# A change to a kernel

A Trainium2 kernel in raw Bass. Each change is traced through the code before it is run; then its result is given, and at the end why.

## The inputs

From the reference program:

~~~python
D_MODEL = 1024
BATCH = 1
SEQ = 256
DEPTH = 1
N_HEADS = 8
QK_NOPE_DIM = 64
QK_ROPE_DIM = 32
V_HEAD_DIM = 64
Q_LORA_RANK = 256
KV_LORA_RANK = 256
ROPE_THETA = 10000.0
ATTN_WIDTH = N_HEADS * V_HEAD_DIM
Q_BLOCK = 128
FOURIER_GROUPS = 8
FOURIER_GROUP_DIM = 64
FOURIER_WIDTH = FOURIER_GROUPS * FOURIER_GROUP_DIM
N_BRANCHES = 2
N_EXPERT_GROUPS = 4
EXPERTS_PER_GROUP = 8
N_EXPERTS = N_EXPERT_GROUPS * EXPERTS_PER_GROUP
TOP_K_INNER = 2
D_EXPERT = 256
N_ADA = 6
EPS = 1e-6
IN_SIZES = (Q_LORA_RANK, KV_LORA_RANK, QK_ROPE_DIM, FOURIER_WIDTH, N_BRANCHES * D_MODEL)
IN_SPLITS = tuple(int(v) for v in np.cumsum(IN_SIZES)[:-1])
IN_COLS = int(sum(IN_SIZES))
DEPTH_2 = 2
GRID_W = 64
CTX_LEN = 256
HEAD_DIM = 64
NA_HEADS = D_MODEL // 2 // HEAD_DIM
NA_WIN_ROWS = 8
NA_WIN_COLS = 16
DIFF_HEAD_DIM = 64
DIFF_V_DIM = 2 * DIFF_HEAD_DIM
DIFF_HEADS = D_MODEL // 2 // DIFF_V_DIM
NA_WIDTH = NA_HEADS * HEAD_DIM
DIFF_QK_WIDTH = DIFF_HEADS * 2 * DIFF_HEAD_DIM
N_MOD = 9
def setup_inputs(seed=0):
    out = dict(first_inputs(seed))
    for name, value in second_inputs(seed + 1).items():
        if name != "x":
            out[name + "_2"] = value
    return out
def setup_inputs(seed=0):
    import zlib
    import numpy as np
    out = dict(_drawn_inputs(seed))
    spreads = {}
    factors = {'g_norm_mix': 8.0,
     'g_q_lat': 8.0,
     'g_kv_lat': 8.0,
     'b_gates': 8.0,
     'g_norm_ffn': 2.821,
     'b_router_group': 6.133,
     'b_router_expert': 8.0,
     'na_rpb_2': 6.134}
    for name, (base, spread) in spreads.items():
        noise = np.random.default_rng([zlib.crc32(name.encode()), seed]).standard_normal(out[name].shape)
        drawn = base * np.exp(spread * noise) if base else spread * noise
        out[name] = __import__('jax').numpy.asarray(drawn.astype(out[name].dtype))
    for name, factor in factors.items():
        out[name] = (out[name] * factor).astype(out[name].dtype)
    return out
~~~

## The kernel

This version passes the check below. Parts that the changes do not touch are left out, as marked.

~~~python
import concourse.bass as bass
from concourse import mybir
from contextlib import ExitStack
import numpy as np
P = 128
D = 1024
KD = D // P
S = 256
TB = S // P
EPS = 1e-6
H1, NOPE, ROPE, VD = 8, 64, 32, 64
QKD = NOPE + ROPE
# ... lines 13 to 19 left out
NA_H, DF_H, HD = 8, 4, 64
NKT = 2 * TB
# ... lines 22 to 52 left out
MOD_AT, _n = {}, 0
for _name, _c in (("first", 8), ("gates", 13), ("moe", 25), ("ctx_ff", FF_UNITS), ("ff00", FF_UNITS),
                  ("mixer", 5), ("ff01", FF_UNITS), ("ff10", FF_UNITS), ("cin", 6), ("ff11", 3)):
    MOD_AT[_name] = _n
# ... lines 57 to 74 left out
def build(nc, pages, mpages, acts, vecs, mbias, small):
# ... lines 76 to 78 left out
    with ctx:
# ... lines 80 to 82 left out
        def sem(name):
            if name not in sems:
                sems[name] = ctx.enter_context(nc.semaphore(name))
            return sems[name]
# ... lines 87 to 101 left out
        XR = sb("XR", [P, KD, S])
# ... lines 103 to 131 left out
        ST = sb("ST", [P, 32])
# ... lines 133 to 154 left out
        V1 = reg(8448, TB, H1 * VD)
# ... lines 156 to 158 left out
        PT1 = XR[:, 4:8, :].rearrange("p (a b) t -> p a b t", a=2)
# ... lines 160 to 202 left out
        QA = reg(0, 4, S)
        KA = reg(1024, 4, 2 * S)
        VA = reg(3072, NKT, 512)
        P2 = reg(5120, 2, 2, 512)
        PROBA = reg(5120, 4, 512)
        PROBD = [P2[:, 0], P2[:, 1], CTf[:, 0:1024].rearrange("p (m t) -> p m t", m=2)]
        PT2 = reg(7168, 2, NKT, S)
# ... lines 210 to 250 left out
        s_modp = sem("mod_product")
        s_tile = sem("tile_done")
        s_fa = sem("act_read_tile")
        s_fd = sem("dve_read_tile")
        s_modev = sem("mod_taken")
# ... lines 256 to 271 left out
        tiles, order = {}, []
        freed = {"act": 0, "dve": 0}
        done = [0]
        def tile(name, n, banks, reader, page=None, own=None, free=None):
            for i in range(n):
                ends = page(i) if callable(page) else None if page is None else page + i
                if own is not None:
                    ready = own
                elif ends is None:
                    done[0] += 1
                    ready = (s_tile, done[0])
                else:
                    ready = (s_page, ends + 1)
                if free is not None:
                    rel = free(i)
                else:
                    freed[reader] += 1
                    rel = ({"act": s_fa, "dve": s_fd}[reader], freed[reader])
                b = banks[i % len(banks)]
                tiles[name, i] = (b, ready, rel)
                order.append((name, i))
# ... lines 293 to 315 left out
        turned(3)
        for q in range(2):
            tile(f"g{q}", 1, ((5, 2)[q],), "act", G_AT[q])
        for h in range(H1 + 3):
            if h == 2:
# ... lines 321 to 331 stand in the diff
            tile(f"g{q}", 1, ((1, 0)[(q - 3) % 2],), "act", G_AT[q])
        for half in range(2):
            for kind in range(2):
                for q in (2 * half, 2 * half + 1):
                    tile(f"br{'af'[kind]}{q}", 1, ((2, 3), (4, 5))[kind][q % 2:q % 2 + 1], "dve",
# ... lines 337 to 347 left out
        sums("acc_00", PA["ff00"] + FF_UNITS * UNIT_PAGES - 1)
        tile("kac0", 1, (4,), "act")
        tile("ss6", 1, (MISC,), "act")
        tile("kac1", 1, (5,), "act")
        tile("kax", 2, (0, 1), "act", page=PA["proj_a"])
# ... lines 353 to 369 stand in the diff
            tile(f"kb{'xc'[c]}{i}", 1, (((2, 3), (0, 1))[i][c],), ("dve", "act")[c], page=PA["proj_b"] + 2 + i if c else None)
        for q in range(2):
            tile(f"qb{q}", 1, (q,), "dve", PA["proj_b"] + q)
        turned2(0), key2(0, 0), turned2(1), key2(0, 1), key2(1, 0), turned2(2), key2(1, 1), turned2(3)
        tile("vb0", 2, (0, 1), "dve", page=lambda j: PA["proj_b"] + 4)
# ... lines 375 to 387 left out
        tile("sssub", 2, (0, 1), None, own=None, free=lambda i: (sem("sub_norm"), i + 1))
# ... lines 389 to 402 left out
        prev_free, last = {}, {}
        for key in order:
            b, _, rel = tiles[key]
            prev_free[key] = last.get(b)
            last[b] = rel
        def bank(name, i=0):
            return PS[tiles[name, i][0]]
        def opened(pe, name, i=0):
            if prev_free[name, i] is not None:
                pe.wait_ge(*prev_free[name, i])
            return bank(name, i)
        def filled(eng, name, i=0):
            eng.wait_ge(*tiles[name, i][1])
            return bank(name, i)
# ... lines 417 to 557 left out
            def link(ins):
                chain[0] += 1
                ins.then_inc(sem("pool_chain"), 1)
                pool.wait_ge(sem("pool_chain"), chain[0])
# ... lines 562 to 618 left out
        def _(pe):
# ... lines 620 to 633 left out
            def mod_product(m, i=0, nv=1):
                pe.wait_ge(s_macc, i * 2 + (m + 1))
                if m:
                    pe.wait_ge(s_modev, i * 2 + m)
# ... lines 638 to 643 left out
            def norm_chunk(n, c):
# ... lines 645 to 648 left out
                if c == NCH - 1:
                    last.then_inc(s_tile, 1)
# ... lines 651 to 660 left out
            def tile_page(ps, x, w, high, low):
                for k in range(KD):
# ... lines 663 to 668 left out
                    for h in range(2):
                        last = mm(ps[:, h * S:(h + 1) * S], w(0, k, h), x[1][:, k, :], start=False, stop=(k == KD - 1),
                                  skip_group_check=True)
# ... lines 672 to 685 left out
            def ff_pass(name, norm_of, between=()):
# ... lines 687 to 694 left out
                def unit(u, i, vectors):
# ... lines 696 to 709 left out
                    if vectors:
                        for at_unit, ss in MID_NORM[name]:
                            if u >= at_unit:
                                pe.wait_ge(*tiles[ss, 0][2])
# ... lines 714 to 721 left out
                    for j in range(2):
                        pe.wait_ge(s_hid, i * 4 + (2 * U + j + 3))
                        for b in range(KD):
                            last = down(b, j)
                            if u == n - 1 and j == 1 and b % 2 and b < KD - 1:
                                last.then_inc(s_tile, 1)
# ... lines 728 to 748 left out
            def row_turn(j):
                pe.wait_ge(sem("row_copied") if j < 3 else sem("last_row_copied"), j + 1 if j < 3 else 1)
                for b in range(2):
                    c = S + 2 * BY_PE[j] + b
                    last = mm(PS[MODB][:, c:c + 1], ROWS[j][:, b * P:(b + 1) * P], ONES[0:1, 0:1], start=True, stop=True,
                              skip_group_check=True)
                return last
            def column_sum(j):
                pe.wait_ge(sem("first_summed"), j + 1)
                for b in range(2):
                    c = S + 2 * BY_DVE[j] + b
                    mm(PS[MODB][:, c:c + 1], MACC[:, j // 2, j % 2, b * P:(b + 1) * P], ONES[:, 0:1], start=True, stop=True,
                       skip_group_check=True)
# ... lines 762 to 784 left out
            last.then_inc(s_tile, 1)
# ... lines 786 to 790 left out
            last.then_inc(s_tile, 1)
# ... lines 792 to 796 left out
            mm(ps[NOPE:QKD, 0:S], ROTA[NOPE:QKD, NOPE:QKD], KS[NOPE:QKD, :], start=True, stop=True).then_inc(s_tile, 1)
            def gate(q):
                linear(G_AT[q], opened(pe, f"g{q}"), Y)
            def up_query(t):
# ... lines 801 to 806 left out
                last.then_inc(s_tile if t < 3 else s_page, 1)
            def up_key(t):
# ... lines 809 to 814 left out
                last.then_inc(s_tile if t < 1 else s_page, 1)
            def turn_query(t):
                ps = opened(pe, f"rot{t}")
                pe.wait_ge(sem("q_sin"), t + 1)
                mm(ps[NOPE:QKD, :], ROTA[NOPE:QKD, NOPE:QKD], QS[NOPE:QKD, 2 * t:2 * t + 2, :].rearrange("p a t -> p (a t)"),
                   start=True, stop=True).then_inc(s_tile, 1)
# ... lines 821 to 831 left out
            w = shaped([a[:, 0:KL * H1 * VD] for a in arrived(UP_AT["uv"])], "p (k n) -> p k n", k=KL)
            for t in range(TB):
# ... lines 834 to 837 left out
                last.then_inc(s_tile if t < TB - 1 else s_page, 1)
# ... lines 839 to 843 left out
            def scores1(h):
# ... lines 845 to 847 left out
                for qb in range(TB):
                    last = mm(ps[:, qb * S:(qb + 1) * S], QK[:, h, qb * P:(qb + 1) * P], KH[:, h, :],
                              start=True, stop=True)
                last.then_inc(s_tile, 1)
            def turn1(h):
                ps = opened(pe, f"pt{h}")
                pe.wait_ge(sem("pn1"), h + 1)
                for kb in range(TB):
                    for qb in range(TB):
# ... lines 857 to 872 stand in the diff
                    for t in range(4):
                        tb, fp = t // 2, t % 2
                        ps = opened(pe, "fd", t)
                        for q in range(2):
                            last = mm(ps[:, q * S:(q + 1) * S], FT[:, 2 * fp + q, tb * P:(tb + 1) * P],
                                      DFTD[:].rearrange("p c n -> p (c n)"), start=True, stop=True)
# ... lines 879 to 890 stand in the diff
            for t in range(2):
                ps = opened(pe, "fs", t)
                for q in range(2):
                    ft = 2 * t + q
                    for c in range(4):
                        last = mm(ps[:, q * S:(q + 1) * S], U2[:, c // 2, c % 2, ft * P:(ft + 1) * P],
                                  DFTS[:, c // 2, c % 2, :], start=(c == 0), stop=(c == 3))
                last.then_inc(s_tile, 1)
# ... lines 899 to 901 left out
            for half in range(2):
                for kind, x in ((0, [a[:, 0:4, :] for a in YC]), (1, [a[:, 4:8, :] for a in YC])):
                    if half == 0:
                        pe.wait_ge(*((sem("at_done"), 4), (sem("fo_done"), 2))[kind])
                    for q in (2 * half, 2 * half + 1):
                        ps = opened(pe, f"br{'af'[kind]}{q}")
                        last = linear(BR_AT + 2 * half + kind, ps, x, k_tiles=4, wcol=512, off=(q % 2) * S, inc=(q % 2 == 1))
                        if q % 2 == 0:
                            last.then_inc(s_tile, 1)
# ... lines 911 to 926 left out
            def logits():
                ps = opened(pe, "rt")
                for k in range(KD):
                    pe.wait_ge(s_yf, KD + k + 1)
                    last = mm(ps[0:NG + NEXP, 0:S], WRT[:, k, :], XS[:, k, :], start=(k == 0), stop=(k == KD - 1),
                              skip_group_check=True)
                last.then_inc(s_tile, 1)
            def turn_logits():
# ... lines 935 to 938 left out
                last.then_inc(s_tile, 1)
# ... lines 940 to 944 left out
            def ranks():
# ... lines 946 to 948 left out
                mm(ps[:, 0:2 * NG], TRI, OH.rearrange("p t g -> p (t g)"), start=True, stop=False, skip_group_check=True)
                mm(ps[:, NG:2 * NG], ONES[:], OH[:, 0, :], start=False, stop=True, skip_group_check=True)
                mm(ps[:, 2 * NG:3 * NG], ONES[:], OH[:, 0, :], start=True, stop=False, skip_group_check=True)
                mm(ps[:, 2 * NG:3 * NG], ONES[:], OH[:, 1, :], start=False, stop=True, skip_group_check=True)\
                    .then_inc(sem("ranked"), 1)
            def gather(j, r):
# ... lines 955 to 963 left out
                for k in range(4):
                    for t in range(TB):
                        last = mm(ps[:, k * P:(k + 1) * P], YT[:, t, (4 * r + k) * P:(4 * r + k + 1) * P], EM[j % 2][:, t, :],
                                  start=(t == 0), stop=(t == TB - 1), skip_group_check=True)
                last.then_inc(s_gat, 1)
            def aux(j):
# ... lines 970 to 978 left out
                for t in range(TB):
                    last = mm(ps[:, S:S + NE8], EM[j % 2][:, t, :], CW8[:, t, :], start=(t == 0), stop=(t == TB - 1),
                              skip_group_check=True)
                last.then_inc(s_aux, 1)
            def to_tokens(ps, slots, r):
                for b in range(2):
                    k = 2 * r + b
                    for j in slots:
                        for part in OS[j]:
                            last = mm(ps[:, b * S:(b + 1) * S], part[:, k * P:(k + 1) * P], ET[:, j % 3, :],
                                      start=(j == slots[0] and part is OS[j][0]), stop=(j == slots[-1] and part is OS[j][1]),
                                      skip_group_check=True)
# ... lines 991 to 999 left out
            def last_scatter():
                for r in range(4):
                    if r % 2 == 0:
                        pe.wait_ge(s_osl, 2 * (GSLOTS - 1) + r // 2 + 1)
                    to_tokens(opened(pe, "acc_moe", r), (GSLOTS - 1,), r).then_inc(s_tile, 1)
            def gate_up(t, half):
# ... lines 1006 to 1023 left out
                for k in range(KD):
# ... lines 1025 to 1027 left out
                    for part in range(2):
                        last = mm(out[:, part, :], x[0][:, k, :], low_of(u, part, k), start=False, stop=(k == KD - 1),
                                  skip_group_check=True)
# ... lines 1031 to 1047 left out
            def turn_hid(t):
# ... lines 1049 to 1052 left out
                if t in MOD_JOBS and t <= 15:
                    pe.wait_ge(s_modev, MOD_AT["moe"] + MOD_JOBS.index(t))
# ... lines 1055 to 1057 left out
            def down(t):
# ... lines 1059 to 1066 left out
                if u in SPLIT_DOWN:
# ... lines 1068 to 1070 left out
                    for j in range(2):
                        for n in range(2):
                            o, cols = PS[out_banks(slot_j)[n]][:, :], slice(n * 512, (n + 1) * 512)
                            mm(o, HTH[:, j, :], wh[j][:, cols], start=False, stop=False, skip_group_check=True)
                            mm(o, HTL[:, j, :], wh[j][:, cols], start=False, stop=False, skip_group_check=True)
                            last = mm(o, HTH[:, j, :], wl[j][:, cols], start=False, stop=(u % NE8 == NE8 - 1 and j == 1),
                                      skip_group_check=True)
# ... lines 1078 to 1080 left out
                for j in range(2):
                    for n in range(2):
                        last = mm(PS[out_banks(slot_j)[n]][:, :], HTT[:, j, :], w[:, j * D + n * 512:j * D + n * 512 + 512],
                                  start=(u % NE8 == 0 and j == 0), stop=(u % NE8 == NE8 - 1 and j == 1), skip_group_check=True)
# ... lines 1085 to 1127 left out
            def mid_norm(name, u, n):
                pe.wait_ge(s_modev, MOD_AT[name] + u - 1)
# ... lines 1130 to 1132 left out
            mod_product(MOD_AT["mixer"] - 1)
            linear(PA["proj_a"], opened(pe, "kac0"), YC, inc=False, ready=lambda k: y_ready(5, k)).then_inc(s_tile, 1)
            norm(6)
            linear(PA["proj_a"] + 1, opened(pe, "kac1"), YC, inc=False).then_inc(s_tile, 1)
# ... lines 1137 to 1148 left out
            mod_product(MOD_AT["mixer"])
            for q in range(2):
                linear(QA_AT[q], opened(pe, "qa", q), Y)
            mod_product(MOD_AT["mixer"] + 1)
            value(VA_AT[1], opened(pe, "va1x"), Y, s_tile)
            def turn2(name, semn, a, src):
                ps = opened(pe, name)
                pe.wait_ge(sem(semn), a + 1)
                for kt in range(NKT):
                    last = nc.tensor.transpose(ps[:, kt * P:(kt + 1) * P], src[:, kt * P:(kt + 1) * P], IDENT[:])
# ... lines 1159 to 1191 stand in the diff
                for q in range(2):
                    last = mm(ps[:, q * S:(q + 1) * S], ROTB[:], BS[:, t, q, :], start=True, stop=True)
                last.then_inc(s_tile, 1)
            def key2(i, c):
                last = linear(PA["proj_b"] + 2 + i, opened(pe, f"kb{'xc'[c]}{i}"), (Y, YC)[c], inc=(c == 1))
                if c == 0:
                    last.then_inc(s_tile, 1)
            pe.wait_ge(sem("in_mid"), 16 * N_MID)
            for q in range(2):
                linear(PA["proj_b"] + q, opened(pe, f"qb{q}"), Y)
# ... lines 1202 to 1209 left out
            mod_product(MOD_AT["mixer"] + 2)
            value(PA["proj_b"] + 4, opened(pe, "vb0", 0), Y, None)
            value(PA["proj_b"] + 4, opened(pe, "vb0", 1), YC, s_page)
            value(PA["proj_b"] + 5, opened(pe, "vb1x"), Y, s_tile)
            mod_product(MOD_AT["mixer"] + 3)
            def subnorm_sum(t):
                ps = opened(pe, "sssub", t)
                pe.wait_ge(sem("sub_sq"), t + 1)
                for c in range(4):
                    last = mm(ps[:, c:c + 1], XR[:, 2 * t + c // TB, c % TB * P:(c % TB + 1) * P], ONES[:, 0:1],
                              start=True, stop=True, skip_group_check=True)
                last.then_inc(s_tile, 1)
            for a in range(DF_N + 3):
                if a < DF_N:
                    h, qb = a // TB, a % TB
                    if a == 0:
                        pe.wait_ge(sem("rope2"), 1)
                        pe.wait_ge(s_fa, tiles["kbc1", 0][2][1])
                    for mp in range(2):
                        o = HD * mp
                        ps = opened(pe, f"sd{2 * a + mp}")
                        mm(ps[:, :], QA[o:o + HD, h, qb * P:(qb + 1) * P], KA[o:o + HD, h, :],
                           start=True, stop=True).then_inc(s_tile, 1)
                if a == 1:
                    value(PA["proj_b"] + 5, opened(pe, "vb1c"), YC, s_page)
                if 2 <= a < DF_N + 2:
                    turn2(f"ptd{a - 2}", "pn3", a - 2, PROBD[(a - 2) % 3][:, 0, :])
                if a >= 3:
                    b = a - 3
                    h, qb = b // TB, b % TB
                    if qb == 1:
                        if h == 0:
                            pe.wait_ge(s_fd, tiles["vb1c", 0][2][1])
                        ps = opened(pe, f"od{h}")
                        pe.wait_ge(sem("pt3"), b + 1)
                        for kt in range(NKT):
                            last = mm(ps[:, 0:S], VA[:, kt, h * P:(h + 1) * P], PT2[:, h % 2, kt, :],
                                      start=(kt == 0), stop=(kt == NKT - 1))
                        last.then_inc(s_tile, 1)
                if a == DF_N + 2:
                    subnorm_sum(0)
            def subnorm_spread(t):
                pe.wait_ge(sem("sub_diagonal"), t + 1)
                mm(bank("sssub", t)[:, :], ONES[:], RT[:], start=True, stop=True, skip_group_check=True)\
                    .then_inc(sem("sub_spread"), 1)
            def out_half(q, half):
                w = shaped(arrived(PA["aout"] + q), "p (k n) -> p k n", k=KD)
                ps = opened(pe, "aout", q) if half == 0 else bank("aout", q)
# ... lines 1258 to 1309 left out
        def _(act):
            f = nc.scalar.activation
            chain = [0]
            def link(ins):
                chain[0] += 1
                ins.then_inc(s_ac, 1)
                act.wait_ge(s_ac, chain[0])
# ... lines 1317 to 1322 left out
            def norm_squares(n, source=None, page=None):
# ... lines 1324 to 1327 left out
                for c in range(NCH):
                    if source is not None:
                        act.wait_ge(s_fd, tiles[source, c][2][1])
# ... lines 1331 to 1349 left out
            def split(p, i=0):
# ... lines 1351 to 1353 left out
                f(WH[:, p % SLOTS, :], raw[:, p % SLOTS, :], ACT.Copy).then_inc(s_hi, 1)
# ... lines 1355 to 1378 left out
            def soft_exp(out, ps, bias, total):
                return f(out, ps, ACT.Exp, bias=bias, accum_out=total)
# ... lines 1381 to 1389 left out
            def row_copy(j):
                act.wait_ge(sem("row_summed"), j + 1)
                f(ROWS[j], PS[1 + j][0:1, 0:FU], ACT.Copy).then_inc(sem("row_copied"), 1)
# ... lines 1393 to 1403 left out
            ps = filled(act, "q")
            f(XR[:, 0:KL, :], ps[:, :].rearrange("p (a t) -> p a t", a=2), ACT.Square).then_inc(sem("lat_sq"), 1)
            after(PA["win_q"])
            ps = filled(act, "kv")
            f(XR[:, KL:2 * KL, :], ps[:, :].rearrange("p (a t) -> p a t", a=2), ACT.Square).then_inc(sem("lat_sq"), 1)
            ps = filled(act, "sslat")
# ... lines 1410 to 1415 left out
            def gates(qs):
                for q in qs:
                    ps = filled(act, f"g{q}")
# ... lines 1419 to 1425 left out
            def exp1(h):
                act.wait_ge(sem("mx1"), h + 1)
                ps = bank(f"s{h}")
                for qb in range(TB):
                    c = 4 * (h % 2) + qb
                    last = soft_exp(PROB1[h % 3][:, qb, :], ps[:, qb * S:(qb + 1) * S], ST[:, c:c + 1], ST[:, c + 2:c + 3])
                last.then_inc(sem("exp1"), 1)
            def copy1(h):
# ... lines 1434 to 1443 stand in the diff
            for q in range(4):
                after(BR_AT + q)
            norm(1, "wout", PA["wout"])
            after(PA["wout"] + 3)
            def state_norm():
                norm_result(3)
                norm_squares(4)
            def expert_split(u, part):
# ... lines 1452 to 1454 left out
                f(PAIRH[u % 2][:, part, :], expert_raw(u, part), ACT.Copy).then_inc(s_mhi, 1)
            def gathered_hi(j, r):
                act.wait_ge(s_gat, 2 * j + r + 1)
                ps = PS[gather_bank(j, r)]
                f(XGH[j][:, 4 * r:4 * r + 4, :], ps[:, :].rearrange("p (k n) -> p k n", k=4), ACT.Copy).then_inc(s_xh, 1)
            def hid_copy(t):
# ... lines 1461 to 1463 left out
                f(HTH if t in SPLIT_JOBS else HTT, PS[TURN][:, 0:2 * P].rearrange("p (j n) -> p j n", j=2), ACT.Copy)\
                    .then_inc(s_ght, 1)
            def down_split(u):
# ... lines 1467 to 1469 left out
                for j in range(2):
                    last = f(down_high(u)[j], down_page(u)[:, j * D:(j + 1) * D], ACT.Copy)
                last.then_inc(sem("expert_down_high"), 1)
            def out_copy(j):
# ... lines 1474 to 1476 left out
                for n in range(2):
                    f(OS[j][0][:, n * 512:(n + 1) * 512], PS[out_banks(j)[n]][:, :], ACT.Copy).then_inc(s_os, 1)
            for a in range(4):
                act.wait_ge(sem("tokens_turned"), a + 1)
                f(YT[:, a // 2, (a % 2) * 512:(a % 2) * 512 + 512], PS[1 + a][:, :], ACT.Copy).then_inc(sem("tokens_copied"), 1)
# ... lines 1482 to 1484 left out
            def split_halves(part):
                act.wait_ge(*expert_in(0, part))
                for half in range(2):
                    cols = slice(half * PAGE // 2, (half + 1) * PAGE // 2)
                    f(PAIRH[0][:, part, cols], expert_raw(0, part)[:, cols], ACT.Copy)\
# ... lines 1490 to 1549 left out
            def queries(base):
                for q in range(2):
                    free(f(QA[:, 2 * q:2 * q + 2, :], two(filled(act, "qa", q)), ACT.Copy, scale=HD ** -0.5), "qa", q)
                    after(base + q)
            def key_half(nm, i, q, c):
                free(f(KA[:, 2 * q:2 * q + 2, c * S:(c + 1) * S], two(filled(act, nm, i)), ACT.Copy), nm, i)
            key_half("kac0", 0, 0, 1)
            norm_result(6)
            key_half("kac1", 0, 1, 1)
            for q in range(2):
                key_half("kax", q, q, 0)
                after(PA["proj_a"] + q)
            after(VA_AT[0])
# ... lines 1563 to 1580 stand in the diff
            for q in range(2):
                key_half(f"kbc{q}", 0, q, 1)
                after(PA["proj_b"] + 2 + q)
            def sub_squares(t):
                act.wait_ge(s_fd, tiles[f"od{2 * t + 1}", 0][2][1])
                if t == 0:
                    act.wait_ge(sem("na_split"), 1)
                f(XR[:, 2 * t:2 * t + 2, :], MG[:, 2 * t:2 * t + 2, :], ACT.Square).then_inc(sem("sub_sq"), 1)
            def sub_root(t):
                f(ST[:, 16 + 4 * t:20 + 4 * t], filled(act, "sssub", t)[:, 0:4], ACT.Sqrt, bias=EPSC[:, 0:1], scale=1.0 / P)\
                    .then_inc(sem("sub_root"), 1)
            after(PA["proj_b"] + 4)
            for a in range(DF_N + 2):
                if a < DF_N:
                    for mp in range(2):
                        act.wait_ge(sem("mx3"), 2 * a + mp + 1)
                        c = 4 * (a % 2) + mp
                        soft_exp(PROBD[a % 3][:, mp, :], bank(f"sd{2 * a + mp}")[:, :], ST[:, c:c + 1], ST[:, c + 2:c + 3])\
                            .then_inc(sem("exp3"), 1)
                if a >= 2:
                    b = a - 2
                    ps = filled(act, f"ptd{b}")
                    h, qb = b // TB, b % TB
                    f(PT2[:, h % 2, :, qb * P:(qb + 1) * P], ps[:, :].rearrange("p (a t) -> p a t", a=NKT), ACT.Copy)\
# ... lines 1605 to 1619 left out
            for q in range(4):
                free(f(CG[:, 2 * q:2 * q + 2, :], two(filled(act, f"cg{q}")), ACT.Copy), f"cg{q}")
# ... lines 1622 to 1634 left out
        def _(dve):
            v = nc.vector
            chain = [0]
            def link(ins):
                chain[0] += 1
                ins.then_inc(s_dc, 1)
                dve.wait_ge(s_dc, chain[0])
            def free(ins, name, i=0):
                assert tiles[name, i][2][0] == s_fd
                ins.then_inc(s_fd, 1)
# ... lines 1645 to 1667 left out
            def mod_take(m, i=0, nv=1):
# ... lines 1669 to 1671 left out
                v.tensor_tensor(cols(MODT), mod_bank(m, i)[:, S:S + 4].rearrange("p (b v) -> p b v", v=2)[:, :, 0:nv], cols(MB),
                                ALU.add).then_inc(s_modev, 1)
# ... lines 1674 to 1676 left out
            def norm_coef(n):
                dve.wait_ge(*tiles[f"ss{n}", 0][2])
                v.reciprocal(RT[:, 0:S], RT[:, 0:S]).then_inc(s_ri, 1)
# ... lines 1680 to 1779 left out
            v.memset(ST[:, 26:27], 0.0).then_inc(s_macc, len(FIRST))
# ... lines 1781 to 1784 left out
            v.tensor_tensor(MODT[:, 0:16, 0], PS[MODB][:, S:S + 16], MB[:, 0:16, 0], ALU.add).then_inc(s_modev, len(FIRST))
            dve.wait_ge(s_modev, MOD_AT["gates"])
# ... lines 1787 to 1793 left out
            dve.wait_ge(*tiles["kr", 0][2])
            v.memset(ST[:, 28:29], 0.0).then_inc(sem("kr_sin"), 1)
            dve.wait_ge(*tiles["sslat", 0][2])
# ... lines 1797 to 1825 left out
            def turned(t):
                ps, k = filled(dve, f"rot{t}"), slice(2 * t, 2 * t + 2)
                dve.wait_ge(*tiles[f"qh{t}", 0][2])
# ... lines 1829 to 1845 left out
            dve.wait_ge(*tiles["rotk", 0][2])
# ... lines 1847 to 1849 left out
            dve.wait_ge(*tiles["rot3", 0][2])
            v.memset(ST[:, 31:32], 0.0).then_inc(sem("rope1"), 1)
            mod_step(10, (0,))
            mod_step(11, (0,))
            def max1(h):
                ps = filled(dve, f"s{h}")
                c = 4 * (h % 2)
                v.tensor_reduce(ST[:, c:c + 2], two(ps), AX.X, ALU.max, negate=True).then_inc(sem("mx1"), 1)
# ... lines 1858 to 1864 left out
            for h in range(H1 + 4):
# ... lines 1866 to 1881 left out
                if h >= 4:
                    if (h - 4) % 2 == 1:
                        pr = (h - 4) // 2
                        free(split(filled(dve, f"o{pr}")[:, 0:S], OPERANDS["yc"], pr), f"o{pr}")
            dve.wait_ge(s_fd, tiles["o3", 0][2][1])
            v.memset(ST[:, 31:32], 0.0).then_inc(sem("at_done"), 4)
# ... lines 1888 to 1890 left out
            dve.wait_ge(*tiles["fs", 1][2])
            v.memset(ST[:, 30:31], 0.0).then_inc(sem("fo_done"), 2)
# ... lines 1893 to 1898 left out
            dve.wait_ge(s_fa, tiles["g7", 0][2][1])
            dve.wait_ge(s_modev, 12)
# ... lines 1901 to 1917 left out
            dve.wait_ge(s_modev, MOD_AT["moe"] - 1)
# ... lines 1919 to 1936 left out
            dve.wait_ge(*tiles["rtt", 0][2])
# ... lines 1938 to 2066 left out
            for t in range(NJOB):
# ... lines 2068 to 2095 left out
                if j > 1 and 1 <= e <= 4:
                    if e == 1 and j == 2:
                        dve.wait_ge(s_modev, (ADA + 48) // 2)
# ... lines 2099 to 2122 left out
            mod_take(MOD_AT["mixer"] - 1)
            norm(6)
            dve.wait_ge(sem("in_mid"), 16 * N_MID)
            for h in range(NA_H):
                last = v.tensor_tensor(bias_of(h), bias_of(h), MASK[:].unsqueeze(1).broadcast_to([P, 6, GRID]), ALU.add)
            link(last)
            def take_value(name, i, q, c):
                free(v.tensor_copy(VA[:, 2 * c:2 * c + 2, q * S:(q + 1) * S], two(filled(dve, name, i))), name, i)
            mod_sum(MOD_AT["mixer"], (1,))
            take_value("va0", 0, 0, 0)
            take_value("va0", 1, 0, 1)
# ... lines 2134 to 2162 stand in the diff
                ps, scale = filled(dve, name), HD ** -0.5 if t < 2 else 1.0
                x = QA[:, 2 * t:2 * t + 2, :] if t < 2 else KA[:, 2 * (t - 2):2 * (t - 2) + 2, 0:S]
                v.scalar_tensor_tensor(out=BS[:, t, :, :], in0=two(ps), scalar=scale, in1=CSB[:, 1:2, :].broadcast_to([P, 2, S]),
                                       op0=ALU.mult, op1=ALU.mult).then_inc(sem("b_sin"), 1)
                free(v.scalar_tensor_tensor(out=x, in0=two(ps), scalar=scale, in1=CSB[:, 0:1, :].broadcast_to([P, 2, S]),
                                            op0=ALU.mult, op1=ALU.mult), name)
                dve.wait_ge(*tiles[name, 0][2])
            def turned2(t):
                ps = filled(dve, f"rotb{t}")
                x = QA[:, 2 * t:2 * t + 2, :] if t < 2 else KA[:, 2 * (t - 2):2 * (t - 2) + 2, 0:S]
# ... lines 2173 to 2178 left out
            mod_sum(MOD_AT["mixer"] + 2, (1,))
# ... lines 2180 to 2182 left out
            dve.wait_ge(*tiles["rotb3", 0][2])
            v.memset(ST[:, 31:32], 0.0).then_inc(sem("rope2"), 1)
            mod_step(MOD_AT["mixer"] + 3)
            take_value("vb0", 0, 0, 0)
            take_value("vb0", 1, 0, 1)
            mod_take(MOD_AT["mixer"] + 3)
            take_value("vb1x", 0, 1, 0)
            def maxd(a):
                for mp in range(2):
                    ps = filled(dve, f"sd{2 * a + mp}")
                    c = 4 * (a % 2) + mp
                    v.tensor_reduce(ST[:, c:c + 1], ps[:, :], AX.X, ALU.max, negate=True).then_inc(sem("mx3"), 1)
            def normd(a):
                c = 4 * (a % 2)
                dve.wait_ge(sem("exp3"), 2 * a + 2)
                link(v.reciprocal(ST[:, c + 2:c + 4], ST[:, c + 2:c + 4]))
                prob = PROBD[a % 3]
                link(v.tensor_scalar(prob[:, 1, :], prob[:, 1, :], ST[:, c + 3:c + 4], LAMT[:, 4:5], ALU.mult, ALU.mult))
                v.scalar_tensor_tensor(out=prob[:, 0, :], in0=prob[:, 0, :], scalar=ST[:, c + 2:c + 3],
                                       in1=prob[:, 1, :], op0=ALU.mult, op1=ALU.subtract)\
                    .then_inc(sem("pn3"), 1)
            for a in range(DF_N + 4):
# ... lines 2205 to 2208 left out
                if a == 1:
                    split(XR[:, 0:4, :], OPERANDS["y"], slice(0, 4)).then_inc(sem("na_split"), 1)
                    take_value("vb1c", 0, 1, 1)
                if a >= 4 and (a - 4) % 2 == 1:
                    h = (a - 4) // 2
                    free(v.tensor_copy(MG[:, h, :], filled(dve, f"od{h}")[:, 0:S]), f"od{h}")
            for t in range(2):
                k, root = slice(2 * t, 2 * t + 2), ST[:, 16 + 4 * t:20 + 4 * t]
                dve.wait_ge(sem("sub_root"), t + 1)
                link(v.reciprocal(root, root))
# ... lines 2219 to 2224 left out
                link(v.scalar_tensor_tensor(out=MG[:, k, :], in0=MG[:, k, :], scalar=LAMT[:, 5:6], in1=two(bank("sssub", t)),
                                            op0=ALU.mult, op1=ALU.mult))
                split(MG[:, k, :], OPERANDS["y"], slice(4 + 2 * t, 6 + 2 * t)).then_inc(sem("sub_norm"), 1)
            dve.wait_ge(*tiles["od3", 0][2])
            residual("aout", (HT, modcol(MOD0 + 40)))
            norm(7)
            mod_sum(MOD_AT["mixer"] + 4, (1,))
# ... lines 2232 to 2250 left out
            for q in range(4):
                ps = filled(dve, f"ch{q}")
                dve.wait_ge(*tiles[f"cg{q}", 0][2])
                free(v.tensor_tensor(UU[:, 2 * q:2 * q + 2, 1:S + 1], two(ps), CG[:, 2 * q:2 * q + 2, :], ALU.mult), f"ch{q}")
                dve.wait_ge(*tiles[f"ch{q}", 0][2])
# ... lines 2256 to 2389 left out
~~~

## The check

Each version is built for the chip and then run in the instruction-level simulator with its race detector on. The run must end, and the outputs must be finite and agree with the reference within bounds. A version can fail by a data race, a semaphore race, a deadlock, NaN or inf, wrong values, a read of memory that it has not written, or a refusal by the build. The simulator fills memory that was never written with NaN and refuses most reads of bytes that still belong to an earlier tile.

## Change 1, to the kernel above

~~~diff
--- before.py
+++ after.py
@@ -321,11 +321,11 @@
                 tile("fd", 4, (3, 4, 5, 2), "dve")
             if h < H1:
                 tile(f"s{h}", 1, ((0, 1)[h % 2],), None, free=lambda i, h=h: (sem("exp1"), h + 1))
+            if h >= 4 and h % 2 == 0:
+                tile(f"o{(h - 4) // 2}", 1, ((3, 7)[((h - 4) // 2) % 2],), "dve",
+                     own=(sem("o1_done"), (h - 4) // 2 + 1))
             if 2 <= h < H1 + 2:
                 tile(f"pt{h - 2}", 1, ((2, 5)[h % 2],), None, free=lambda i, h=h: (sem("pt1"), h - 1))
-            if h >= 3 and (h - 3) % 2 == 0:
-                tile(f"o{(h - 3) // 2}", 1, ((3, 7)[((h - 3) // 2) % 2],), "dve",
-                     own=(sem("o1_done"), (h - 3) // 2 + 1))
         tile("g2", 1, (0,), "act", G_AT[2])
         tile("fs", 2, (2, 3), "dve")
         for q in range(3, 8):
@@ -353,17 +353,22 @@
         tile("va0", 2, (2, 3), "dve", page=lambda j: VA_AT[0])
         tile("qa", 2, (0, 1), "act", page=lambda q: QA_AT[q])
         tile("va1x", 1, (4,), "dve")
-        NA_N = NA_H * TB
+        NA_PAIRS = NA_H // 2
+        NA_N = NA_PAIRS * TB
         for a in range(NA_N + 3):
             if a < NA_N:
-                tile(f"sa{a}", 1, ((0, 1, 7)[a % 3],), None, free=lambda i, a=a: (sem("exp2"), a + 1))
+                for side in range(2):
+                    tile(f"sa{2 * a + side}", 1, (((0, 1), (7, 6))[a % 2][side],), None,
+                         free=lambda i, a=a, side=side: (sem("exp2"), 2 * a + side + 1))
             if a == 1:
                 tile("va1c", 1, (5,), "dve", VA_AT[1])
+            if a >= 4 and a % 2 == 0:
+                tile(f"oa{(a - 4) // 2}", 1, ((4, 5)[((a - 4) // 2) % 2],), "dve",
+                     own=(sem("oa_done"), (a - 4) // 2 + 1))
             if 2 <= a < NA_N + 2:
-                tile(f"pta{a - 2}", 1, ((2, 3)[a % 2],), None, free=lambda i, a=a: (sem("pt2"), a - 1))
-            if a >= 3 and (a - 3) % 4 == 1:
-                tile(f"oa{(a - 3) // 4}", 1, ((4, 5)[((a - 3) // 4) % 2],), "dve",
-                     own=(sem("oa_done"), (a - 3) // 4 + 1))
+                for side in range(2):
+                    tile(f"pta{2 * (a - 2) + side}", 1, ((2, 3)[side],), None,
+                         free=lambda i, a=a, side=side: (sem("pt2"), 2 * (a - 2) + side + 1))
         def turned2(t):
             tile(f"rotb{t}", 1, ((4, 5)[t % 2],), "dve")
         def key2(i, c):
@@ -857,16 +862,15 @@
                         last = nc.tensor.transpose(ps[:, kb * S + qb * P:kb * S + (qb + 1) * P],
                                                    PROB1[h % 3][:, qb, kb * P:(kb + 1) * P], IDENT[:])
                 last.then_inc(s_tile, 1)
-            def pv1(h):
-                if h % 2 == 0:
-                    opened(pe, f"o{h // 2}")
-                ps = bank(f"o{h // 2}")
-                pe.wait_ge(sem("pt1"), h + 1)
-                o = VD * (h % 2)
+            def pv1(pair):
+                ps = opened(pe, f"o{pair}")
+                pe.wait_ge(sem("pt1"), 2 * pair + 2)
                 for kb in range(TB):
-                    last = mm(ps[o:o + VD, 0:S], V1[:, kb, h * VD:(h + 1) * VD], PT1[:, h % 2, kb, :],
-                              start=(kb == 0), stop=(kb == TB - 1), skip_group_check=True)
-                return last
+                    for side in range(2):
+                        h = 2 * pair + side
+                        last = mm(ps[VD * side:VD * (side + 1), 0:S], V1[:, kb, h * VD:(h + 1) * VD], PT1[:, side, kb, :],
+                                  start=(kb == 0), stop=(kb == TB - 1), skip_group_check=True)
+                last.then_inc(sem("o1_done"), 1)
             for h in range(H1 + 3):
                 if h == 2:
                     pe.wait_ge(s_fd, tiles["f", 1][2][1])
@@ -879,12 +883,10 @@
                         last.then_inc(s_tile, 1)
                 if h < H1:
                     scores1(h)
+                if h >= 4 and h % 2 == 0:
+                    pv1((h - 4) // 2)
                 if 2 <= h < H1 + 2:
                     turn1(h - 2)
-                if h >= 3:
-                    last = pv1(h - 3)
-                    if (h - 3) % 2 == 1:
-                        last.then_inc(sem("o1_done"), 1)
             gate(2)
             mod_product(12)
             pe.wait_ge(s_fd, tiles["fd", 3][2][1])
@@ -1159,33 +1161,34 @@
                 last.then_inc(s_tile, 1)
             for a in range(NA_N + 3):
                 if a < NA_N:
-                    h, qb = a // TB, a % TB
-                    o = HD * (h % 2)
+                    pair, qb = a // TB, a % TB
                     if a == 0:
                         pe.wait_ge(s_fa, tiles["qa", 1][2][1])
-                    ps = opened(pe, f"sa{a}")
-                    mm(ps[:, :], QA[o:o + HD, h // 2, qb * P:(qb + 1) * P], KA[o:o + HD, h // 2, :],
-                       start=True, stop=True).then_inc(s_tile, 1)
+                    if a == 1:
+                        pe.wait_ge(s_modev, MOD_AT["mixer"] + 2)
+                    ps = [opened(pe, f"sa{2 * a + side}") for side in range(2)]
+                    for side in range(2):
+                        rows = slice(HD * side, HD * (side + 1))
+                        mm(ps[side][:, :], QA[rows, pair, qb * P:(qb + 1) * P], KA[rows, pair, :],
+                           start=True, stop=True).then_inc(s_tile, 1)
                 if a == 1:
                     value(VA_AT[1], opened(pe, "va1c"), YC, s_page)
+                if a >= 4 and a % 2 == 0:
+                    pair = (a - 4) // 2
+                    if pair == 0:
+                        pe.wait_ge(s_fd, tiles["va1c", 0][2][1])
+                    ps = opened(pe, f"oa{pair}")
+                    pe.wait_ge(sem("pt2"), 4 * pair + 4)
+                    for kt in range(NKT):
+                        for side in range(2):
+                            h = 2 * pair + side
+                            last = mm(ps[HD * side:HD * (side + 1), 0:S], VA[:, kt, h * HD:(h + 1) * HD], PT2[:, side, kt, :],
+                                      start=(kt == 0), stop=(kt == NKT - 1), skip_group_check=True)
+                    last.then_inc(sem("oa_done"), 1)
                 if 2 <= a < NA_N + 2:
-                    turn2(f"pta{a - 2}", "pn2", a - 2, PROBA[:, (a - 2) % 4, :])
-                if a >= 3:
-                    b = a - 3
-                    h, qb = b // TB, b % TB
-                    if qb == 1:
-                        if h == 0:
-                            pe.wait_ge(s_fd, tiles["va1c", 0][2][1])
-                        if h % 2 == 0:
-                            opened(pe, f"oa{h // 2}")
-                        ps = bank(f"oa{h // 2}")
-                        pe.wait_ge(sem("pt2"), b + 1)
-                        o = HD * (h % 2)
-                        for kt in range(NKT):
-                            last = mm(ps[o:o + HD, 0:S], VA[:, kt, h * HD:(h + 1) * HD], PT2[:, h % 2, kt, :],
-                                      start=(kt == 0), stop=(kt == NKT - 1), skip_group_check=True)
-                        if h % 2 == 1:
-                            last.then_inc(sem("oa_done"), 1)
+                    for side in range(2):
+                        b = 2 * (a - 2) + side
+                        turn2(f"pta{b}", "pn2", b, PROBA[:, b % 4, :])
             def turned2(t):
                 ps = opened(pe, f"rotb{t}")
                 pe.wait_ge(sem("b_sin"), t + 1)
@@ -1434,10 +1437,10 @@
                 ps = filled(act, f"pt{h}")
                 f(PT1[:, h % 2, :, :], ps[:, :].rearrange("p (a t) -> p a t", a=2), ACT.Copy).then_inc(sem("pt1"), 1)
             for h in range(H1 + 2):
+                if h >= 2:
+                    copy1(h - 2)
                 if h < H1:
                     exp1(h)
-                if h >= 2:
-                    copy1(h - 2)
             act.wait_ge(sem("lam_dot"), 1)
             f(LAMT[:, 2:4], LAMT[:, 0:2], ACT.Exp).then_inc(sem("lam_exp"), 1)
             gates(range(2, 8))
@@ -1563,18 +1566,18 @@
             queries(QA_AT[0])
             f(ST[:, 24:25], EPSC[:, 0:1], ACT.Exp)
             for a in range(NA_N + 2):
-                if a < NA_N:
-                    act.wait_ge(sem("mx2"), a + 1)
-                    c = 4 * (a % 2)
-                    soft_exp(PROBA[:, a % 4, :], bank(f"sa{a}")[:, :], ST[:, c:c + 1], ST[:, c + 2:c + 3])\
-                        .then_inc(sem("exp2"), 1)
-                if a >= 2:
-                    b = a - 2
-                    ps = filled(act, f"pta{b}")
-                    h, qb = b // TB, b % TB
-                    f(PT2[:, h % 2, :, qb * P:(qb + 1) * P], ps[:, :].rearrange("p (a t) -> p a t", a=NKT), ACT.Copy)\
-                        .then_inc(sem("pt2"), 1)
-                if a == 3:
+                for side in range(2):
+                    if a >= 2:
+                        qb = a % TB
+                        ps = filled(act, f"pta{2 * (a - 2) + side}")
+                        f(PT2[:, side, :, qb * P:(qb + 1) * P], ps[:, :].rearrange("p (a t) -> p a t", a=NKT), ACT.Copy)\
+                            .then_inc(sem("pt2"), 1)
+                    if a < NA_N:
+                        b, c = 2 * a + side, 4 * (a % 2) + side
+                        act.wait_ge(sem("mx2"), b + 1)
+                        soft_exp(PROBA[:, b % 4, :], bank(f"sa{b}")[:, :], ST[:, c:c + 1], ST[:, c + 2:c + 3])\
+                            .then_inc(sem("exp2"), 1)
+                if a == 2:
                     after(VA_AT[1])
             for q in range(2):
                 after(PA["proj_b"] + q)
@@ -2134,29 +2137,31 @@
             mod_step(MOD_AT["mixer"] + 1)
             mod_take(MOD_AT["mixer"] + 1)
             take_value("va1x", 0, 1, 0)
-            def maxa(a):
-                h, qb = a // TB, a % TB
-                ps = filled(dve, f"sa{a}")
-                c = 4 * (a % 2)
+            def maxa(a, side):
+                h, qb = 2 * (a // TB) + side, a % TB
+                ps = filled(dve, f"sa{2 * a + side}")
+                c = 4 * (a % 2) + side
                 link(v.tensor_tensor(ps[:, 0:S].rearrange("p (r c) -> p r c", c=GRID),
                                      ps[:, 0:S].rearrange("p (r c) -> p r c", c=GRID),
                                      bias_of(h)[:, 2 - 2 * qb:6 - 2 * qb, :], ALU.add))
                 v.tensor_reduce(ST[:, c:c + 1], ps[:, :], AX.X, ALU.max, negate=True).then_inc(sem("mx2"), 1)
             def norma(a):
                 c = 4 * (a % 2)
-                dve.wait_ge(sem("exp2"), a + 1)
-                link(v.reciprocal(ST[:, c + 2:c + 3], ST[:, c + 2:c + 3]))
-                v.tensor_scalar(PROBA[:, a % 4, :], PROBA[:, a % 4, :], ST[:, c + 2:c + 3], None, ALU.mult)\
-                    .then_inc(sem("pn2"), 1)
+                dve.wait_ge(sem("exp2"), 2 * a + 2)
+                link(v.reciprocal(ST[:, c + 2:c + 4], ST[:, c + 2:c + 4]))
+                for side in range(2):
+                    prob = PROBA[:, (2 * a + side) % 4, :]
+                    v.tensor_scalar(prob, prob, ST[:, c + 2 + side:c + 3 + side], None, ALU.mult).then_inc(sem("pn2"), 1)
             for a in range(NA_N + 4):
                 if a < NA_N:
-                    maxa(a)
+                    maxa(a, 0)
+                    maxa(a, 1)
                 if 1 <= a <= NA_N:
                     norma(a - 1)
                 if a == 1:
                     take_value("va1c", 0, 1, 1)
-                if a >= 4 and (a - 4) % 4 == 3:
-                    pr = (a - 4) // 4
+                if a >= 5 and a % 2 == 1:
+                    pr = (a - 5) // 2
                     free(v.tensor_copy(XR[:, pr, :], filled(dve, f"oa{pr}")[:, 0:S]), f"oa{pr}")
             def sines2(t):
                 name = f"qb{t}" if t < 2 else f"kbx{t - 2}"
~~~

### Trace

1. The diff, hunk by hunk.
 - Tile list, first attention: `o{pair}` (banks 3, 7) moves to even h >= 4, between `s` and `pt`.
 - Tile list, NA attention: `NA_N` goes from 16 to 8. There are two `sa` tiles per trip (banks 0, 1 or 7, 6) and two `pta` tiles (banks 2, 3). `oa` (banks 4, 5) sits at even a >= 4.
 - PE: `pv1(pair)` does both heads and runs before `turn1`. The NA loop issues paired scores, then PV, then turns, and has a new wait on `s_modev`.
 - ACT: `copy1` precedes `exp1`. In NA, the copy precedes the exp per side, and `after(VA_AT[1])` comes at a == 2.
 - DVE: `maxa(a, side)`, `norma` with a two-column reciprocal, and `oa` taken at odd a >= 5.

2. First attention, tile order against PE order. The list gives fd, s, o, pt per trip; PE runs fd, `scores1`, `pv1`, `turn1`. At h=4 this is s4, o0, pt2; at h=10 it is o3 alone. `o` carries `own`, so it takes no `done[0]` number and the s/pt numbering of `s_tile` stays. Its DVE release numbers still follow fd and precede fs. DVE frees o0..o3 at h=5, 7, 9, 11 inside `range(H1 + 4)`. The counts agree.

3. Can `copy1` overwrite PT1 under a pending PV? `copy1(2)` writes PT1[:, 0] and waits only for pt2. PE at h=4 issues `pv1(0)` and then `turn1(2)`; the Trainium skill's TensorE page says matmuls start and complete in program order, so the pt2 increment implies that pv1(0) has read PT1. The middle case `copy1(4)` follows pv1(1) at h=6 likewise, and the last is pv1(2) at h=8 before `turn1(6)`. The new order is needed and present.

4. Does `pv1` see its data? Pair 0 waits for pt1 >= 2 (heads 0, 1) and pair 3 for pt1 >= 8; ACT gives 8. The two sides interleave in one bank with `start=(kb == 0)`, side 0 on partitions 0-63 and side 1 on 64-127. The start flag clears bank × written quadrants only, so quadrants 0-1 and 2-3 do not disturb each other. K is 128 rows for both, so these are column tiles and not row tiles.

5. Does `copy1` before `exp1` lock up? ACT at h waits for `turn1(h-2)`. That needs pn1 >= h-1, hence exp1 of head h-2, done two trips earlier. `scores1(h)` opens on exp1 >= h-1, also done. `pv1` at h needs pt1 >= h-2, given by copy1(h-3) in ACT trip h-1. PROB1 slot h%3: exp1(h) waits mx1, which follows scores1(h), behind turn1(h-3) in PE order. The body of `norm1` is left out, but a lag of one or two trips fits this. No cycle appears.

6. NA numbering. List order for a=0: sa0, sa1; a=1: sa2, sa3, va1c; a=2: sa4, sa5, pta0, pta1; a=4: sa8, sa9, oa0, pta4, pta5; a=10: oa3. PE matches each, with one `s_tile` increment per sa and per pta. exp2, mx2, pn2 and pt2 each reach 16 as before, and oa_done reaches 4. va1c precedes oa0 in both the list and DVE, so `s_fd` releases agree.

7. Bank 6 is new for scores. Is it shared with the modulation bank? The definition of MODB is left out. At a == 1, the first use of banks 7 and 6, PE waits for `s_modev >= MOD_AT["mixer"] + 2`. `mod_product(m)` waits for modev >= m, so the take of m brings it to m+1; `mod_take(mixer+1)` stands before maxa(0, 0) on DVE and its product was issued before the loop. The value is exact and reachable. A MISC tile there is covered by `opened`.

8. The reverse: `mod_product(mixer+2)` after the loop writes MODB. Its PE position follows turn2 of b=15, which waits for pn2 >= 16; `norma(7)` waits for exp2 >= 16, so the last read of sa15 in bank 6 is finished. That direction is ordered too.

9. Scores: side 0 uses rows 0-63 and side 1 rows 64-127, hence different row tiles of one tiling mode, which must not write one bank and quadrant at once. Even a has 0 and 1, odd a has 7 and 6. Each is 512 fp32, one bank. Distinct banks close this.

10. PROBA has four slots, b % 4. Exp b=4 (a=2) overwrites slot 0, which turn b=0 reads. Scores of a=2 are issued before that turn, so mx2 does not protect it. ACT first executes `filled(act, "pta0")`, completion of turn 0, then exp 4. Side 1: pta1, then exp 5. At a=7, pta10 precedes exp 14. The per-side swap closes the hazard, and through turn's pn2 wait also covers the DVE scaling of that slot.

11. PT2[:, side]: pair 0 covers b=0..3, copied in ACT trips 2 and 3, with `qb = a % TB` equal to (a-2) % 2. oa0 at a=4 waits pt2 >= 4. The overwrite with b=4 waits for pta4, issued after oa0's matmuls. Last: oa3 waits for 16, reached in ACT trip 9. VA is covered by the kept `va1c` wait at pair 0; the sides use separate quadrants of the bank.

12. ST: maxima in 0, 1 or 4, 5; sums in 2, 3 or 6, 7. maxa(2, 0) rewrites column 0 after norma(0) waited for exp2 >= 2 in DVE trip 1. Exp 4 rewrites sum column 2 after pta0, hence after pn2 >= 1, whose tensor_scalar read that column. Side 1 matches with pn2 >= 2. The reciprocal and the bias addition are linked before their readers.

13. Heads: PE uses pair and rows 64*side, DVE bias h = 2*(a//2)+side, V columns h*64, result XR[:, pr]. These agree.

14. NA deadlock. ACT trip a needs turn a-2, PE trip a. PE needs exp2 >= 2a-2 (ACT trip a-2), pt2 >= 2a-4 (ACT trip a-1), pn2 from DVE trip a-1, whose exp2 need is 2a-2. The oa release needed at a=8 (oa0) comes in DVE trip 5. DVE trip 11 takes oa3, issued at PE a=10. `after(VA_AT[1])` at ACT a=2 follows a product issued in PE trip 1, which asks nothing of later ACT work. All dependencies point backwards.

15. Forecast: the riskiest new access is exp b writing PROBA[b % 4], closed by the preceding `filled(act, f"pta{2 * (a - 2) + side}")`; bank 6 comes second, closed by the modev wait. No printed line leads to a failure. What remains is a left-out use of `NA_N` or of bank 6.

Verdict before the run: it passes the check (chance of passing: 88 in 100).

### Result

The version passed the check. It also gave the right result on a Trainium2 chip.

## Why change 1 passed

A near version failed with a data race:

~~~text
PsumBankConflict: PSUM bank conflict (core 0): PE WRITE(bank6) and the earlier DVE READ(bank6) both use PSUM bank 6, partitions 0-31, and nothing orders them: the earlier instruction is DVE instruction #1334 and engine PE is only synchronized with DVE instructions through #1333.
Prior Instruction I-17542 : DVE TensorTensor wait:S[mod_product]>=70 out=[dt.float32@MODT_set+276:[[416, 128], [2, 2]]] in=[dt.float32@bank6_set+256:[[512, 128], [2, 2]], dt.float32@MB_set+276:[[416, 128], [2, 2]]] op=AluOpType.add  update:S[mod_taken]++1
[cut]
~~~

From that version to this one:

~~~diff
--- before.py
+++ after.py
@@ -1165,4 +1165,6 @@
                     if a == 0:
                         pe.wait_ge(s_fa, tiles["qa", 1][2][1])
+                    if a == 1:
+                        pe.wait_ge(s_modev, MOD_AT["mixer"] + 2)
                     ps = [opened(pe, f"sa{2 * a + side}") for side in range(2)]
                     for side in range(2):
~~~

The easiest place to break is bank 6. The change gives `sa3`, `sa7`, `sa11` and `sa15` that bank through `((0, 1), (7, 6))[a % 2][side]`. `opened` waits only for the previous tile in the list, and the modulation products do not pass through that list in the printed code. The near version's message shows that such a product lives in `bank6`: the DVE `TensorTensor` reads two columns, 256 = S and 258 (step 2, count 2), and writes `MODT` from 276 = 4 * 69.

Its wait `mod_product>=70` is m + 1, so m = 69, which is `MOD_AT["mixer"] + 1`. That makes the mixer base 68. Without the added lines PE was synchronized through DVE #1333, one short of this take, #1334. The PE write is likely the `sa3` score matmul; the cut message does not name it.

The line `pe.wait_ge(s_modev, MOD_AT["mixer"] + 2)` at `a == 1` waits for 70, the count that this take's own increment produces. It can be met, because the product is issued before the loop and `mod_take(MOD_AT["mixer"] + 1)` stands ahead of `maxa`. Before the change, scores used banks 0, 1 and 7, so bank 6 needed no such wait here. The rule that two engines need an order on one bank and quadrant comes from the message and the skill's PSUM page.

The trace in hindsight. The forecast was right. Step 7 decided it: it asked whether bank 6 is shared with the modulation bank and closed on the wait for `MOD_AT["mixer"] + 2`. Step 8 closed the return to that bank through pn2 >= 16 and exp2 >= 16. Step 7 rested on an unprinted `MODB`; the near run's message settles that the modulation take reads bank 6. Step 5 rested on the left-out `norm1`, and step 15 kept open left-out uses of `NA_N` and bank 6; the pass shows no fault from them in the simulator, and the chip run gave the right result. Step 15 put the `PROBA` overwrite ahead of bank 6; removing the `PROBA` order was not run.

To carry over. When a change gives tiles a PSUM bank that another mechanism uses outside the tile list, check for an explicit wait on that user's last read before the first write, and for an order back to its next write.
